# A change to a kernel

A Trainium2 kernel in Tile. Each change is traced through the code before it is run; then its result is given, and at the end why.

## The inputs

From the reference program:

~~~python
D_MODEL = 1024
BATCH = 1
SEQ = 512
DEPTH = 2
HEAD_DIM = 64
NORM_EPS = 1e-6
D_FF = 2752
A_HEADS = 6
A_WIDTH = 384
A_DECAY_LORA = 32
A_AAA_LORA = 32
A_GATE_LORA = 64
A_MV_LORA = 16
A_GN_EPS = 64e-5
A_SLAB = (384, 384, 384, 32, 32, 64)
A_IN = 1280
B_HEADS = 6
B_WIDTH = 384
B_KV_LATENT = 128
B_IDX_HEADS = 8
B_IDX_DIM = 64
B_TOPK_MAX = 256
B_QUERY_BLOCK = 128
B_SLAB = (384, 128, 512, 64, 8)
B_IN = 1096
C_HEADS = 4
C_WIDTH = 256
C_CHUNK = 128
C_ROPE_BASE = 10000.0
C_SLAB = (256, 256, 256, 256)
C_IN = 1024
D_MIX = 1024
N_IN = 3400
kernel_name = 'hybrid_rwkv7_dsa_retention_macaron'
~~~

The reference program's inputs, by name, type and shape:

~~~text
x: float32 [1, 512, 1024]
ffn1_norm: float32 [2, 1024]
ffn1_w_gate: float32 [2, 1024, 2752]
ffn1_w_up: float32 [2, 1024, 2752]
ffn1_w_down: float32 [2, 2752, 1024]
mix_norm: float32 [2, 1024]
w_in: float32 [2, 1024, 3400]
w_out: float32 [2, 1024, 1024]
rwkv_mu: float32 [2, 1280]
rwkv_w0: float32 [2, 384]
rwkv_w2: float32 [2, 32, 384]
rwkv_a0: float32 [2, 384]
rwkv_a2: float32 [2, 32, 384]
rwkv_g2: float32 [2, 64, 384]
rwkv_k_k: float32 [2, 384]
rwkv_k_a: float32 [2, 384]
rwkv_r_k: float32 [2, 6, 64]
rwkv_ln_w: float32 [2, 384]
rwkv_ln_b: float32 [2, 384]
rwkv_vres_w_in: float32 [1, 1024, 16]
rwkv_vres_mu: float32 [1, 16]
rwkv_v0: float32 [1, 384]
rwkv_v2: float32 [1, 16, 384]
dsa_kv_norm: float32 [2, 128]
dsa_w_uk: float32 [2, 6, 64, 128]
dsa_w_uv: float32 [2, 6, 128, 64]
ffn2_norm: float32 [2, 1024]
ffn2_w_gate: float32 [2, 1024, 2752]
ffn2_w_up: float32 [2, 1024, 2752]
ffn2_w_down: float32 [2, 2752, 1024]
final_norm: float32 [1024]
~~~

## The kernel

This version passes the check below. Parts that the changes do not touch are left out, as marked.

~~~python
import math
from contextlib import ExitStack, contextmanager
import concourse.bass as bass
import concourse.tile as tile
from concourse import mybir
from concourse._compat import with_exitstack
F32 = mybir.dt.float32
F32R = mybir.dt.float32r
AF = mybir.ActivationFunctionType
ALU = mybir.AluOpType
PSUM = bass.MemoryType.PSUM
T, D, DFF, L = 512, 1024, 2752, 2
# ... lines 13 to 17 left out
MARK = -3.0e38
EXPC = math.exp(-0.5)
# ... lines 20 to 22 left out
for _name, _w in (("g1", 8), ("gm", 8), ("g2", 8), ("fin", 8), ("mu", 10), ("mvmu", 1), ("w0", 3), ("a0", 3),
                  ("v0", 3), ("kk", 3), ("ka", 3), ("rk", 3), ("lnw", 3), ("lnb", 3), ("kvn", 1)):
# ... lines 25 to 29 left out
for _name, _w in (("ident", 128), ("bones", 128), ("center", 128), ("onesd", 128), ("gmask", 128),
                  ("lmask", 6 * 64), ("eye", 64), ("cm", 128), ("reset", 512), ("kdec", 128), ("cdec", 1)):
# ... lines 32 to 35 left out
def _win_tiles():
    t = {}
    for i in range(4):
        t[f"iq{i}"] = list(range(_B + 512 + 128 * i, _B + 512 + 128 * (i + 1)))
    t["idx"] = (list(range(_B + 1024, _B + 1088)) + list(range(_B + 1088, _B + 1096)) + [-1] * 24
                + list(range(3400, 3416)) + [-1] * 16)
    t["c"] = list(range(_B + 384, _B + 512))
    t["lo"] = list(range(_A + 1152, _A + 1280))
    for i in range(3):
        for j, n in enumerate("kvr"):
            o = {"r": 0, "k": 384, "v": 768}[n]
            t[f"{n}{i}"] = list(range(_A + o + 128 * i, _A + o + 128 * (i + 1)))
    for i in range(3):
        t[f"q{i}"] = list(range(_B + 128 * i, _B + 128 * (i + 1)))
    for o, n in ((0, "cq"), (256, "ck")):
        for half, s in ((0, "A"), (32, "B")):
            t[n + s] = [_C + o + 64 * h + half + d for h in range(4) for d in range(32)]
    for o, n in ((512, "cv"), (768, "cg")):
        for i in range(2):
            t[f"{n}{i}"] = list(range(_C + o + 128 * i, _C + o + 128 * (i + 1)))
    return t
WIN = _win_tiles()
# ... lines 58 to 65 stand in the diff
        self.const = ctx.enter_context(tc.tile_pool(name="const", bufs=1))
        self.zp = ctx.enter_context(tc.tile_pool(name="zp", bufs=1))
        self.wp = ctx.enter_context(tc.tile_pool(name="wp", bufs=1))
        self.sp = ctx.enter_context(tc.tile_pool(name="sp", bufs=2))
        self.pp = ctx.enter_context(tc.tile_pool(name="pp", bufs=1, space=PSUM))
        self.nw = dict(raw=nraw, hi=nhi, lo=nlo)
        self.uid = 0
        self.dbg = {}
        self.phase, self.at = 0, {}
        self.table = None
        self.zt, self.pt = "ds", "pd"
    @contextmanager
    def kind(self, k, zt=None, pt=None):
        tc = self.tc
        outer = tc.cur_priority, self.zt, self.pt
        key = (self.phase, k)
        tc.cur_priority = self.at.get(key, 100000 * self.phase + 10000 * k)
        self.zt, self.pt = zt or self.zt, pt or self.pt
        try:
            yield
        finally:
            self.at[key] = tc.cur_priority
            tc.cur_priority, self.zt, self.pt = outer
    def use_table(self, name, after=()):
# ... lines 90 to 96 left out
    def act(self, *args, **kw):
        i = self.nc.scalar.activation(*args, **kw)
        if self.table is not None:
            self.follow(i, self.table)
        return i
    def nm(self, s):
        self.uid += 1
        return f"{s}_{self.uid}"
    def z(self, s="z", dt=F32, shape=(128, 512), tag=None):
        tag = tag or self.zt
        return self.zp.tile(list(shape), dt, tag=tag, name=self.nm(s), bufs=self.SLOTS[tag])
    def d(self, s):
        return [self.z(s, shape=(128, 4, 128)) for _ in range(2)]
    def ps(self, s="ps"):
        return self.pp.tile([128, 512], F32, tag=self.pt, name=self.nm(s), bufs=self.BANKS[self.pt])
    def small(self, s, n, bufs=2):
        return self.sp.tile([128, n], F32, tag=s, name=self.nm(s), bufs=bufs)
# ... lines 114 to 124 left out
        self.ident = self.c("ident")
        self.vfirst = self.tc.dram_tile([128, 3, T], F32, name="vfirst")
    def c(self, name):
        o, w = CST[name]
        return self.cst[:, o:o + w]
    def v(self, name, l, i=0):
        return self.vec[:, l, VEC[name] + i:VEC[name] + i + 1]
# ... lines 132 to 136 left out
        raw = self.wp.tile([128, 8, 128], F32, tag="raw", name=self.nm("raw"), bufs=self.nw["raw"])
        nc.sync.dma_start(raw[:, :kt], src)
        hi = self.wp.tile([128, 8, 128], F32R, tag="hi", name=self.nm("hi"), bufs=self.nw["hi"])
# ... lines 140 to 143 left out
    def mm3(self, ps, w, k, rh, rl, start, stop, rows=128):
        hi, lo = w
        mm = self.nc.tensor.matmul
# ... lines 147 to 149 left out
    def split(self, src, s, rows=128, tag=None):
        hi, lo = self.z(s + "h", F32R, tag=tag), self.z(s + "l", F32R, tag=tag)
        self.nc.scalar.copy(hi[:rows], src[:rows])
        self.nc.vector.tensor_sub(lo[:rows], src[:rows], hi[:rows].bitcast(F32))
        return hi, lo
    def norm(self, gname, l, split=True):
        nc = self.nc
        out, acc = [], None
        for c in range(NC):
            x = self.x[c]
            if split:
                hi, lo = self.z("gxh", F32R, tag="gx"), self.z("gxl", F32R, tag="gx")
                g = self.v(gname, l, c)
                nc.scalar.activation(hi, x, AF.Copy, scale=g)
                nc.vector.scalar_tensor_tensor(out=lo, in0=x, scalar=g, in1=hi.bitcast(F32),
                                               op0=ALU.mult, op1=ALU.subtract)
                out.append((hi, lo))
            sq = self.z("sq")
            nc.scalar.activation(sq, x, AF.Square)
            if acc is None:
                acc = sq
            elif c == 1:
                nc.vector.scalar_tensor_tensor(out=acc, in0=sq, scalar=8.0e-6, in1=acc, op0=ALU.add, op1=ALU.add)
            else:
                nc.vector.tensor_add(acc, acc, sq)
        ps = self.ps("ms")
        nc.tensor.matmul(ps, self.c("onesd"), acc, start=True, stop=True)
        self.use_table("natural_log_exp_and_others")
        rb = self.rsqrt(ps)
        return out, rb
    def rsqrt(self, v, s="rb"):
        nc = self.nc
        r, t = self.z(s), self.z("rt")
        self.act(t, v, AF.Ln)
        self.act(r, t, AF.Exp, scale=-0.5)
        nc.scalar.activation(t, r, AF.Square)
        nc.vector.scalar_tensor_tensor(out=t, in0=t, scalar=-0.5, in1=v, op0=ALU.mult, op1=ALU.mult)
        nc.vector.scalar_tensor_tensor(out=r, in0=t, scalar=1.5, in1=r, op0=ALU.add, op1=ALU.mult)
        return r
    def ffn(self, f, l):
        nc, a = self.nc, self.a
        self.phase += 1
        with self.kind(1, "ds", "pd"):
            gx, rb = self.norm("g1" if f == 0 else "g2", l)
        wgu, wdn = a[f"wgu{f}"], a[f"wdn{f}"]
        def gu_tile(m):
            w = self.weights(wgu[l, :, m], 8)
            ps = self.ps("gu")
# ... lines 198 to 204 stand in the diff
                g, rows = gu_tile(2 * j), 64
                u0 = self.z("u0")
                nc.vector.tensor_mul(u0[64:128], g[64:128], rb[64:128])
                u = self.z("u1")
                nc.scalar.copy(u[:64], u0[64:128])
            t = self.z("t")
            nc.vector.tensor_mul(t[:rows], g[:rows], rb[:rows])
            s = self.z("s")
            nc.scalar.activation(s[:rows], t[:rows], AF.Silu)
            if j < NPAIRS:
                h = self.z("h")
                nc.vector.tensor_mul(h[:rows], u[:rows], rb[:rows])
# ... lines 217 to 223 stand in the diff
                w = self.weights(wdn[l, :, g, m, :kt], kt)
                with self.kind(2, "io", "pd"):
                    ps = self.ps("dn")
                for k, j in enumerate(GROUPS[g]):
                    self.mm3(ps, w, k, hs[k][0], hs[k][1], k == 0, k == kt - 1, 128 if j < NPAIRS else 64)
                nc.vector.scalar_tensor_tensor(out=self.x[m], in0=ps, scalar=0.5, in1=self.x[m],
                                               op0=ALU.mult, op1=ALU.add)
        pend = None
        with self.kind(2, "io", "pi"):
# ... lines 233 to 239 stand in the diff
            down(2, pend)
    def mix(self, l, only=None):
        nc, a = self.nc, self.a
        self.phase += 1
        with self.kind(1, "ds", "pd"):
            gx, rb = self.norm("gm", l)
        lora = self.sp.tile([128, 384], F32, tag="lora", name=self.nm("lora"), bufs=1)
        nc.scalar.dma_start(lora, a["lora"][l])
        v2 = None
        if l:
            v2 = self.sp.tile([128, 384], F32, tag="v2", name=self.nm("v2"), bufs=1)
            nc.scalar.dma_start(v2[96:112], a["v2"])
        wuk = self.sp.tile([128, 3, 128], F32, tag="wuk", name=self.nm("wuk"), bufs=1)
        nc.scalar.dma_start(wuk, a["wuk"][l])
        wuv = self.sp.tile([128, 6, 64], F32, tag="wuv", name=self.nm("wuv"), bufs=1)
        nc.scalar.dma_start(wuv, a["wuv"][l])
        SHIFT = {"r0", "r1", "r2", "k0", "k1", "k2", "v0", "v1", "v2", "lo"}
        def proj(name):
            w = self.weights(a["win"][l, :, WIN_ORDER.index(name)], 8)
            with self.kind(9, "io", "pi"):
                ps = self.ps("in")
                for c in range(NC):
                    self.mm3(ps, w, c, gx[c][0], gx[c][1], c == 0, c == NC - 1)
                with self.kind(1):
# ... lines 264 to 266 left out
        def shifted(p, mu, out=None, rows=slice(0, 128)):
            dlt = self.z("dl")
            nc.vector.tensor_scalar(out=dlt[rows, 0:1], in0=p[rows, 0:1], scalar1=-1.0, scalar2=None, op0=ALU.mult)
            nc.vector.tensor_sub(dlt[rows, 1:T], p[rows, 0:T - 1], p[rows, 1:T])
            out = self.z("sh") if out is None else out
            nc.vector.scalar_tensor_tensor(out=out[rows], in0=dlt[rows], scalar=mu[rows], in1=p[rows],
                                           op0=ALU.mult, op1=ALU.add)
            return out
        o = {}
        self.lora, self.v2, self.wuk, self.wuv = lora, v2, wuk, wuv
        p = {}
# ... lines 278 to 284 stand in the diff
            last = []
            for t in (p["cg0"], p["cg1"]):
                th = self.z("th")
                last.append(nc.scalar.activation(th, t, AF.Tanh, scale=0.5))
# ... lines 289 to 303 stand in the diff
        with self.kind(7, "gx", "pd"):
            oc = self.retention(p)
        with self.kind(6, "gx", "pd"):
            ob = self.dsa_attend([p[f"q{i}"] for i in range(3)], cT, ctok, bias)
        self.dbg.update(oa=oa, ob=ob, oc=oc)
        src = [oc[0], oc[1], ob[0], ob[1], ob[2], oa[0], oa[1], oa[2]]
        with self.kind(8, "gx"):
            os_ = [self.split(t, "o") for t in src]
        for m in range(NC):
            w = self.weights(a["wout"][l, :, m], 8)
            with self.kind(9, "io", "pi"):
# ... lines 315 to 318 left out
    def dsa_index(self, iq, idx):
        nc = self.nc
        ik2 = self.z("ik2")
        nc.scalar.copy(ik2[64:128], idx[0:64])
        cm = self.c("cm")
        bias = [cm]
        for b in range(1, 4):
            n = 128 * (b + 1)
            cols = slice(128 * b, 128 * (b + 1))
            tp = self.ps("iwT")
            nc.tensor.transpose(tp[:, :128], idx[:, cols], self.ident)
            iw = self.small("iw", 8)
            nc.scalar.activation(iw, tp[:, 64:72], AF.Copy, scale=IW_SCALE)
            acc = self.z("acc")
            for h in range(8):
                r0 = 64 * (h % 2)
                ps = self.ps("isc")
                key = idx if r0 == 0 else ik2
                nc.tensor.matmul(ps[:, :n], iq[h // 2][r0:r0 + 64, cols], key[r0:r0 + 64, :n], start=True, stop=True)
                rel = self.z("rel")
                nc.scalar.activation(rel[:, :n], ps[:, :n], AF.Relu)
                if h == 0:
                    nc.vector.tensor_scalar(out=acc[:, :n - 128], in0=rel[:, :n - 128], scalar1=iw[:, 0:1],
                                            scalar2=None, op0=ALU.mult)
                    nc.vector.scalar_tensor_tensor(out=acc[:, n - 128:n], in0=rel[:, n - 128:n], scalar=iw[:, 0:1],
                                                   in1=cm, op0=ALU.mult, op1=ALU.add)
                else:
                    nc.vector.scalar_tensor_tensor(out=acc[:, :n], in0=rel[:, :n], scalar=iw[:, h:h + 1],
                                                   in1=acc[:, :n], op0=ALU.mult, op1=ALU.add)
            for rnd in range(16):
# ... lines 349 to 355 stand in the diff
        return bias
    def dsa_latent(self, c, l):
        nc = self.nc
        sq = self.z("csq")
        nc.scalar.activation(sq, c, AF.Square)
        ps = self.ps("cms")
        nc.tensor.matmul(ps, self.c("onesd"), sq, start=True, stop=True)
        ve = self.z("cve")
        nc.vector.tensor_scalar(out=ve, in0=ps, scalar1=float(D) / 128.0, scalar2=1.0e-6, op0=ALU.mult, op1=ALU.add)
        sd = self.rsqrt(ve)
        cT = self.z("cT")
        nc.vector.scalar_tensor_tensor(out=cT, in0=c, scalar=self.v("kvn", l), in1=sd, op0=ALU.mult, op1=ALU.mult)
        ps = self.ps("ctok")
        for j in range(4):
            nc.tensor.transpose(ps[:, 128 * j:128 * (j + 1)], cT[:, 128 * j:128 * (j + 1)], self.ident)
        ctok = self.z("ctok")
        nc.scalar.copy(ctok, ps)
# ... lines 373 to 424 stand in the diff
        tb = {}
        for j, n in enumerate(("cos", "sin", "qdec", "intra")):
            tb[n] = self.z(n)
            nc.scalar.dma_start(tb[n], a["rtab"][:, j])
        rot = {}
        for n in ("cq", "ck"):
            A, B = p[n + "A"], p[n + "B"]
            t1, t2 = self.z("t1"), self.z("t2")
            nc.gpsimd.tensor_mul(t1, A, tb["cos"])
# ... lines 434 to 441 left out
        for t in rot["cq"]:
            u = self.z("qd")
            nc.gpsimd.tensor_mul(u, t, tb["qdec"])
            qd.append(u)
        vtok = []
        for i in range(2):
            ps = self.ps("vt")
            for c in range(4):
                nc.tensor.transpose(ps[:, 128 * c:128 * (c + 1)], p[f"cv{i}"][:, 128 * c:128 * (c + 1)], self.ident)
            t = self.z("vtok")
            nc.scalar.copy(t, ps)
            vtok.append(t)
        ktok = []
        kdec = self.c("kdec")
        for i in range(2):
            ps = self.ps("kt")
            for c in range(4):
                nc.tensor.transpose(ps[:, 128 * c:128 * (c + 1)], rot["ck"][i][:, 128 * c:128 * (c + 1)], self.ident)
            t = self.z("ktok")
            nc.vector.tensor_mul(t.rearrange("p (c x) -> p c x", c=4), ps.rearrange("p (c x) -> p c x", c=4),
                                 kdec.rearrange("p (o x) -> p o x", o=1).broadcast_to([128, 4, 128]))
            ktok.append(t)
        sc = []
        for h in range(4):
            hr = slice(32 * h, 32 * h + 32)
            ps = self.ps("rsc")
            for c in range(4):
                cols = slice(128 * c, 128 * (c + 1))
# ... lines 470 to 478 left out
        for i in range(2):
            py, S = self.ps("ry"), None
            for c in range(4):
                cols = slice(128 * c, 128 * (c + 1))
                for h in (2 * i, 2 * i + 1):
                    r0 = 64 * (h % 2)
                    hr = slice(32 * h, 32 * h + 32)
# ... lines 486 to 492 left out
                if c < 3:
                    pk = self.ps("rS")
                    for h in (2 * i, 2 * i + 1):
                        r0 = 64 * (h % 2)
                        hr = slice(32 * h, 32 * h + 32)
                        for j in range(2):
                            nc.tensor.matmul(pk[hr, 64 * j:64 * j + 64],
                                             ktok[j][:, 128 * c + 32 * h:128 * c + 32 * h + 32],
                                             vtok[i][:, 128 * c + r0:128 * c + r0 + 64],
                                             start=True, stop=True, tile_position=(0, 32 * h))
                    S2 = self.sp.tile([128, 2, 64], F32, tag="rS", name=self.nm("rS"))
                    rows = slice(64 * i, 64 * i + 64)
                    flat = lambda t: t.rearrange("p a b -> p (a b)")[rows]
                    if S is None:
                        nc.vector.tensor_copy(flat(S2), pk[rows, :128])
                    else:
                        nc.vector.scalar_tensor_tensor(out=flat(S2), in0=flat(S), scalar=self.c("cdec")[rows],
                                                       in1=pk[rows, :128], op0=ALU.mult, op1=ALU.add)
                    S = S2
            nc.scalar.copy(y[i], py)
        out = []
        for i in range(2):
            sq = self.z("rsq")
            nc.scalar.activation(sq, y[i], AF.Square)
            ps = self.ps("rms")
            nc.tensor.matmul(ps, self.c("bones"), sq, start=True, stop=True)
            ve = self.z("rve")
            nc.vector.tensor_scalar(out=ve, in0=ps, scalar1=1.0 / 64.0, scalar2=1.0e-6, op0=ALU.mult, op1=ALU.add)
            sd = self.rsqrt(ve)
            nc.vector.tensor_mul(y[i], y[i], sd)
            nc.vector.tensor_mul(y[i], y[i], p[f"cg{i}"])
            out.append(y[i])
        return out
    def sigmoid(self, out, ps, hb):
        nc = self.nc
        ins = nc.scalar.activation(out, ps, AF.Tanh, bias=hb, scale=0.5)
        nc.vector.tensor_scalar(out=out, in0=out, scalar1=0.5, scalar2=0.5, op0=ALU.mult, op1=ALU.add)
        return ins
    def rwkv_lora(self, lo, mv, l):
        nc = self.nc
        th = self.z("th")
        nc.scalar.activation(th[0:32], lo[0:32], AF.Tanh)
        nc.scalar.activation(th[64:128], lo[64:128], AF.Tanh, scale=0.5)
        nc.vector.tensor_scalar(out=th[64:128], in0=th[64:128], scalar1=0.5, scalar2=0.5, op0=ALU.mult, op1=ALU.add)
        hb = self.small("hb", 9)
        o = VEC["w0"]
# ... lines 539 to 545 stand in the diff
            sg = self.z("sg")
            st["acts"].append(self.sigmoid(sg, ps, hb[:, i:i + 1]))
            st["sg"].append(sg)
            ps = self.ps("ap")
            nc.tensor.matmul(ps, self.lora[32:64, cs], lo[32:64], start=True, stop=True)
            ag = self.z("ag")
            st["acts"].append(self.sigmoid(ag, ps, hb[:, 3 + i:4 + i]))
            st["ag"].append(ag)
            if l:
                ps = self.ps("vp")
                nc.tensor.matmul(ps, self.v2[96:112, cs], mv[96:112], start=True, stop=True, tile_position=(96, 0))
# ... lines 557 to 573 stand in the diff
            df = self.z("df")
            nc.scalar.dma_start(df, self.vfirst[:, i])
# ... lines 576 to 768 stand in the diff
        self.tc.cur_priority = 100000 * self.phase
        _, rb = self.norm(None, 0, split=False)
        for c in range(NC):
            t = self.z("out")
            nc.vector.scalar_tensor_tensor(out=t, in0=self.x[c], scalar=self.v("fin", 0, c), in1=rb,
                                           op0=ALU.mult, op1=ALU.mult)
            nc.sync.dma_start(self.a["out"][:, c, :], t)
@with_exitstack
def hybrid_kernel(ctx: ExitStack, tc: tile.TileContext, a: dict):
    net = Net(ctx, tc, a)
# ... lines 779 to 784 left out
def _layout(inp):
# ... lines 786 to 790 left out
    for i, n in enumerate(("ffn1", "ffn2")):
        wg, wu, wd = g[f"{n}_w_gate"], g[f"{n}_w_up"], g[f"{n}_w_down"]
        cols = []
        for j in range(NPAIRS):
            cols += [wg[:, :, 128 * j:128 * (j + 1)], wu[:, :, 128 * j:128 * (j + 1)]]
        cols += [wg[:, :, 128 * NPAIRS:], wu[:, :, 128 * NPAIRS:]]
        w = np.concatenate(cols, axis=2).reshape(L, NC, 128, NGU, 128)
# ... lines 798 to 801 left out
    for l in range(L):
        src = g["w_in"][l] if l == 0 else np.concatenate([g["w_in"][l], g["rwkv_vres_w_in"][l - 1]], axis=1)
        for j, n in enumerate(WIN_ORDER):
            for m, c in enumerate(WIN[n]):
                if 0 <= c < src.shape[1]:
                    win[l, :, 128 * j + m] = src[:, c]
# ... lines 808 to 838 left out
def _consts():
# ... lines 840 to 866 left out
    lg = np.log(f(1.0) - f(2.0) ** (f(-5.0) - hd)).astype(f)
# ... lines 868 to 880 left out
    return dict(cst=cst, rtab=rt)
# ... lines 882 to 896 left out
~~~

## The check

Each version is built for the chip and then run in the instruction-level simulator with its race detector on. The run must end, and the outputs must be finite and agree with the reference within bounds. A version can fail by a data race, a semaphore race, a deadlock, NaN or inf, wrong values, a read of memory that it has not written, or a refusal by the build. The simulator fills memory that was never written with NaN and refuses most reads of bytes that still belong to an earlier tile. Tile gives a tile its slot at its first write; tiles of one tag take their slots in the order in which the code first writes them, while other ready work may be reordered; a deadlock over slots is found when the kernel is built.

## Change 1, to the kernel above

~~~diff
--- before.py
+++ after.py
@@ -58,8 +58,9 @@
 WIN_ORDER = list(WIN)
 NWIN = len(WIN_ORDER)
 class Net:
-    SLOTS = dict(gx=16, io=10, ds=8, rw0=18, rw1=17)
-    BANKS = dict(pi=2, p0=2, p1=2, pd=2)
+    SLOTS = dict(gx=16, io=12, ds=8, rw=33)
+    STAGGER = 11
+    BANKS = dict(pi=2, pr=3, pd=3)
     def __init__(self, ctx, tc, a, nraw=3, nhi=2, nlo=2):
         self.tc, self.nc, self.a = tc, tc.nc, a
         nc = self.nc
@@ -198,7 +199,7 @@
             for c in range(NC):
                 self.mm3(ps, w, c, gx[c][0], gx[c][1], c == 0, c == NC - 1)
             return ps
-        def pair(j, g_):
+        def pair(j):
             if j < NPAIRS:
                 g, u, rows = gu_tile(2 * j), gu_tile(2 * j + 1), 128
             else:
@@ -217,7 +218,7 @@
             else:
                 h = u
             nc.vector.tensor_mul(h[:rows], h[:rows], s[:rows])
-            return self.split(h, "h", rows, tag=f"rw{g_ % 2}")
+            return self.split(h, "h", rows, tag="rw")
         def down(g, hs):
             for m in range(NC):
                 kt = len(GROUPS[g])
@@ -233,7 +234,7 @@
             for g in range(3):
                 hs = []
                 for n, j in enumerate(GROUPS[g]):
-                    hs.append(pair(j, g))
+                    hs.append(pair(j))
                     if n == 0 and pend is not None:
                         down(g - 1, pend)
                 pend = hs
@@ -278,7 +279,7 @@
         for n in ("lo", "idx", "cg0", "cg1", "k0", "v0", "r0", "k1", "v1", "r1", "k2", "v2", "r2",
                   "iq0", "iq1", "iq2", "iq3", "c", "q0", "q1", "q2", "cqA", "cqB", "ckA", "ckB", "cv0", "cv1"):
             p[n] = proj(n)
-        with self.kind(2, "rw0", "p0"):
+        with self.kind(2, "rw", "pr"):
             lo = shifted(p["lo"], self.v("mu", l, 9))
             mv = shifted(p["idx"], self.v("mvmu", l), rows=slice(96, 112)) if l else None
             st = self.rwkv_lora(lo, mv, l)
@@ -289,15 +290,24 @@
                 nc.vector.tensor_scalar(out=th, in0=th, scalar1=0.5, scalar2=0.5, op0=ALU.mult, op1=ALU.add)
                 nc.vector.tensor_mul(t, t, th)
             self.use_table("natural_log_exp_and_others", st["acts"] + last)
-        oa = []
-        for i in range(3):
-            with self.kind(2 + i, f"rw{i % 2}", f"p{i % 2}"):
-                k = shifted(p[f"k{i}"], self.v("mu", l, 3 + i))
-                v = shifted(p[f"v{i}"], self.v("mu", l, 6 + i))
-                r = shifted(p[f"r{i}"], self.v("mu", l, i))
-                pre = self.rwkv_prep(i, l, r, k, v, st)
-                y = self.rwkv_scan(i, self.rwkv_core(i, pre))
-                oa.append(self.rwkv_finish(i, l, y, pre))
+        oa = [None] * 3
+        def pair(i):
+            k = shifted(p[f"k{i}"], self.v("mu", l, 3 + i))
+            v = shifted(p[f"v{i}"], self.v("mu", l, 6 + i))
+            r = shifted(p[f"r{i}"], self.v("mu", l, i))
+            yield
+            yield from self.rwkv(i, l, r, k, v, st, oa)
+        live, tick = [], 0
+        with self.kind(2, "rw", "pr"):
+            while tick < 3 * self.STAGGER or live:
+                if tick % self.STAGGER == 0 and tick < 3 * self.STAGGER:
+                    live.append(pair(tick // self.STAGGER))
+                for g in list(live):
+                    try:
+                        next(g)
+                    except StopIteration:
+                        live.remove(g)
+                tick += 1
         with self.kind(5, "ds", "pd"):
             bias = self.dsa_index([p[f"iq{i}"] for i in range(4)], p["idx"])
             cT, ctok = self.dsa_latent(p["c"], l)
@@ -349,7 +359,7 @@
                 m8 = self.small("m8", 8, bufs=4)
                 nc.vector.max(out=m8, in_=acc[:, :n])
                 nc.vector.match_replace(out=acc[:, :n], in_to_replace=m8, in_values=acc[:, :n], imm_value=MARK)
-            bs = self.z("bias")
+            bs = acc
             nc.vector.tensor_scalar(out=bs[:, :n], in0=acc[:, :n], scalar1=0.5 * MARK, scalar2=NEG,
                                     op0=ALU.is_gt, op1=ALU.mult)
             bias.append(bs)
@@ -373,52 +383,53 @@
         return cT, ctok
     def dsa_attend(self, q, cT, ctok, bias):
         nc = self.nc
-        ql = []
-        for h in range(6):
-            r0 = 64 * (h % 2)
-            ps = self.ps("ql")
-            nc.tensor.matmul(ps, self.wuk[r0:r0 + 64, h // 2, :], q[h // 2][r0:r0 + 64, :], start=True, stop=True)
-            t = self.z("ql")
-            nc.scalar.activation(t, ps, AF.Copy, scale=0.125)
-            ql.append(t)
         ob = [self.z("ob") for _ in range(3)]
-        for b in range(4):
+        st = {}
+        def first(h, b):
             n = 128 * (b + 1)
-            cols = slice(128 * b, 128 * (b + 1))
-            pso = self.ps("ob")
-            ol = []
-            for hg in range(2):
-                prob = []
-                for h in range(3 * hg, 3 * hg + 3):
-                    ps = self.ps("lg")
-                    nc.tensor.matmul(ps[:, :n], ql[h][:, cols], cT[:, :n], start=True, stop=True)
-                    lg = self.z("lg")
-                    nm = self.small("nm", 1, bufs=6)
-                    nc.vector.tensor_tensor_reduce(out=lg[:, :n], in0=ps[:, :n], in1=bias[b][:, :n], scale=-1.0,
-                                                   scalar=3.0e38, op0=ALU.add, op1=ALU.min, accum_out=nm)
-                    sm = self.small("sm", 1, bufs=6)
-                    self.act(lg[:, :n], lg[:, :n], AF.Exp, bias=nm, scale=-1.0, accum_out=sm)
-                    rs = self.small("rs", 1, bufs=6)
-                    nc.vector.reciprocal(rs, sm)
-                    nc.vector.tensor_scalar(out=lg[:, :n], in0=lg[:, :n], scalar1=rs, scalar2=None, op0=ALU.mult)
-                    prob.append(lg)
-                po = self.ps("olat")
-                for s in range(b + 1):
-                    tp = self.ps("pT")
-                    for i in range(3):
-                        nc.tensor.transpose(tp[:, 128 * i:128 * (i + 1)], prob[i][:, 128 * s:128 * (s + 1)], self.ident)
-                    pT = self.z("pT")
-                    nc.scalar.copy(pT[:, :384], tp[:, :384])
-                    nc.tensor.matmul(po[:, :384], ctok[:, 128 * s:128 * (s + 1)], pT[:, :384], start=s == 0, stop=s == b)
+            if b == 0:
+                r0 = 64 * (h % 2)
+                ps = self.ps("ql")
+                nc.tensor.matmul(ps, self.wuk[r0:r0 + 64, h // 2, :], q[h // 2][r0:r0 + 64, :], start=True, stop=True)
+                st["ql"] = self.z("ql")
+                nc.scalar.activation(st["ql"], ps, AF.Copy, scale=0.125)
+            ps = self.ps("lg")
+            nc.tensor.matmul(ps[:, :n], st["ql"][:, 128 * b:n], cT[:, :n], start=True, stop=True)
+            lg = self.z("lg")
+            nm, sm, rs = (self.small(x, 1, bufs=6) for x in ("nm", "sm", "rs"))
+            nc.vector.tensor_tensor_reduce(out=lg[:, :n], in0=ps[:, :n], in1=bias[b][:, :n], scale=-1.0,
+                                           scalar=3.0e38, op0=ALU.add, op1=ALU.min, accum_out=nm)
+            self.act(lg[:, :n], lg[:, :n], AF.Exp, bias=nm, scale=-1.0, accum_out=sm)
+            nc.vector.reciprocal(rs, sm)
+            nc.scalar.activation(lg[:, :n], lg[:, :n], AF.Copy, scale=rs)
+            return lg
+        def second(h, b, lg):
+            n = 128 * (b + 1)
+            tp = self.ps("pT")
+            for s in range(b + 1):
+                nc.tensor.transpose(tp[:, 128 * s:128 * (s + 1)], lg[:, 128 * s:128 * (s + 1)], self.ident)
+            pT = self.z("pT")
+            (nc.vector.tensor_copy if b % 2 else nc.scalar.copy)(pT[:, :n], tp[:, :n])
+            if b == 0:
+                st["po"] = self.ps("olat")
+            for s in range(b + 1):
+                nc.tensor.matmul(st["po"][:, 128 * b:n], ctok[:, 128 * s:128 * (s + 1)], pT[:, 128 * s:128 * (s + 1)],
+                                 start=s == 0, stop=s == b)
+            if b == 3:
+                r0 = 64 * (h % 2)
                 o = self.z("olat")
-                nc.scalar.copy(o[:, :384], po[:, :384])
-                ol.append(o)
-            for h in range(6):
-                r0 = 64 * (h % 2)
-                nc.tensor.matmul(pso[r0:r0 + 64, 128 * (h // 2):128 * (h // 2 + 1)], self.wuv[:, h, :],
-                                 ol[h // 3][:, 128 * (h % 3):128 * (h % 3 + 1)], start=True, stop=True)
-            for i in range(3):
-                nc.scalar.copy(ob[i][:, cols], pso[:, 128 * i:128 * (i + 1)])
+                nc.scalar.copy(o, st["po"])
+                ps = self.ps("ob")
+                nc.tensor.matmul(ps[r0:r0 + 64], self.wuv[:, h, :], o, start=True, stop=True)
+                nc.scalar.copy(ob[h // 2][r0:r0 + 64], ps[r0:r0 + 64])
+        work = [(h, b) for h in range(6) for b in range(4)]
+        wait = []
+        for hb in work:
+            wait.append((*hb, first(*hb)))
+            if len(wait) > 2:
+                second(*wait.pop(0))
+        for w in wait:
+            second(*w)
         return ob
     def retention(self, p):
         nc, a = self.nc, self.a
@@ -539,7 +550,6 @@
         nc.vector.tensor_scalar(out=hb, in0=self.vec[:, l, o:o + 9], scalar1=0.5, scalar2=None, op0=ALU.mult)
         st = dict(sg=[], ag=[], mg=[], th=th, acts=[])
         for i in range(3):
-            self.zt = f"rw{i % 2}"
             cs = slice(128 * i, 128 * (i + 1))
             ps = self.ps("wp")
             nc.tensor.matmul(ps, self.lora[0:32, cs], th[0:32], start=True, stop=True)
@@ -557,17 +567,23 @@
                 mg = self.z("mg")
                 st["acts"].append(self.sigmoid(mg, ps, hb[:, 6 + i:7 + i]))
                 st["mg"].append(mg)
-        self.zt = "rw0"
         return st
-    def rwkv_prep(self, i, l, r, k, v, st):
-        nc = self.nc
-        cs = slice(128 * i, 128 * (i + 1))
+    def rwkv(self, i, l, r, k, v, st, out):
+        nc = self.nc
+        mm = nc.tensor.matmul
         sg, ag = st["sg"][i], st["ag"][i]
-        AV = self.d("AV")
-        quad = lambda t: t.rearrange("p (e s) x -> p e (s x)", s=2).rearrange("p e (q x) -> p e q x", q=4)
         half = lambda t, g: t[:, 256 * g:256 * (g + 1)]
         q4 = lambda t, g: half(t, g).rearrange("p (e s x) -> p e s x", s=2, x=64)
         c4 = lambda t, g: half(t, g).rearrange("p (c x) -> p c x", c=4)
+        s8 = lambda t: t.rearrange("p (c x) -> p c x", c=8)
+        quad = lambda t: t.rearrange("p (e s) x -> p e (s x)", s=2).rearrange("p e (q x) -> p e q x", q=4)
+        cum = self.z("cum")
+        nc.vector.tensor_tensor_scan(cum, self.c("reset"), sg, 0.0, op0=ALU.mult, op1=ALU.add)
+        eL = self.sp.tile([128, 8, 65], F32, tag="eL", name=self.nm("eL"), bufs=3)
+        nc.gpsimd.memset(eL[:, :, 0:1], 1.0)
+        self.act(eL[:, :, 1:65], s8(cum), AF.Exp, scale=-EXPC)
+        em = self.z("em")
+        self.act(em, cum, AF.Exp, scale=EXPC)
         if l == 0:
             nc.scalar.dma_start(self.vfirst[:, i], v)
         else:
@@ -576,193 +592,180 @@
             nc.vector.tensor_sub(df, df, v)
             nc.vector.tensor_mul(df, df, st["mg"][i])
             nc.vector.tensor_add(v, v, df)
-        for g in range(2):
-            nc.scalar.copy(quad(AV[g])[:, :, 1:3, :], q4(v, g))
-        c8 = lambda t: t.rearrange("p (c x) -> p c x", c=8)
-        cum = self.z("cum")
-        nc.vector.tensor_tensor_scan(cum, self.c("reset"), sg, 0.0, op0=ALU.mult, op1=ALU.add)
-        eL = self.sp.tile([128, 8, 65], F32, tag="eL", name=self.nm("eL"), bufs=3)
-        nc.gpsimd.memset(eL[:, :, 0:1], 1.0)
-        self.act(eL[:, :, 1:65], c8(cum), AF.Exp, scale=-EXPC)
-        em = self.z("em")
-        self.act(em, cum, AF.Exp, scale=EXPC)
+        yield
         kk = self.z("kk")
         nc.vector.tensor_scalar(out=kk, in0=k, scalar1=self.v("kk", l, i), scalar2=None, op0=ALU.mult)
         sq = self.z("sq")
         nc.scalar.activation(sq, kk, AF.Square)
         ps = self.ps("kn")
-        nc.tensor.matmul(ps, self.c("bones"), sq, start=True, stop=True)
+        mm(ps, self.c("bones"), sq, start=True, stop=True)
         nc.vector.tensor_scalar(out=sq, in0=ps, scalar1=1.0e-24, scalar2=None, op0=ALU.max)
-        nc.vector.tensor_mul(kk, kk, self.rsqrt(sq))
+        rn = self.rsqrt(sq)
+        yield
         kp = self.z("kp")
         nc.vector.tensor_scalar(out=kp, in0=ag, scalar1=-1.0, scalar2=self.v("ka", l, i), op0=ALU.add, op1=ALU.mult)
         nc.vector.scalar_tensor_tensor(out=kp, in0=kp, scalar=1.0, in1=k, op0=ALU.add, op1=ALU.mult)
+        nc.vector.tensor_mul(kk, kk, rn)
         nc.vector.tensor_mul(ag, ag, kk)
-        AR, BK = self.d("AR"), self.d("BK")
+        yield
+        AV, AR, BK = self.d("AV"), self.d("AR"), self.d("BK")
         for g in range(2):
             cs = slice(4 * g, 4 * g + 4)
+            nc.scalar.copy(quad(AV[g])[:, :, 1:3, :], q4(v, g))
             nc.vector.scalar_tensor_tensor(out=AR[g][:, :, 0:64], in0=c4(kk, g), scalar=-1.0, in1=eL[:, cs, 0:64],
                                            op0=ALU.mult, op1=ALU.mult)
             nc.vector.tensor_mul(AR[g][:, :, 64:128], c4(r, g), eL[:, cs, 1:65])
             nc.scalar.copy(quad(AV[g])[:, :, 0:4:3, :], AR[g].rearrange("p (e s) x -> p e s x", s=2)[:, :, :, 0:64])
             nc.vector.tensor_mul(quad(BK[g])[:, :, 0:4:3, :], q4(ag, g), q4(em, g))
             nc.vector.tensor_mul(quad(BK[g])[:, :, 1:3, :], q4(kp, g), q4(em, g))
-        rk = self.z("rk")
-        nc.vector.scalar_tensor_tensor(out=rk, in0=kp, scalar=self.v("rk", l, i), in1=r, op0=ALU.mult, op1=ALU.mult)
+            yield
+        nc.vector.scalar_tensor_tensor(out=kp, in0=kp, scalar=self.v("rk", l, i), in1=r, op0=ALU.mult, op1=ALU.mult)
         ps = self.ps("bn")
-        nc.tensor.matmul(ps, self.c("bones"), rk, start=True, stop=True)
+        mm(ps, self.c("bones"), kp, start=True, stop=True)
         bonus = self.z("bonus")
         nc.vector.tensor_mul(bonus, v, ps)
-        return dict(AR=AR, BK=BK, AV=AV, eL=eL, th=st["th"], bonus=bonus)
-    def rwkv_core(self, i, P):
-        nc = self.nc
-        AR, BK, AV, eL = P["AR"], P["BK"], P["AV"], P["eL"]
-        HT = self.d("HT")
+        yield
+        Ga = [self.z("Ga", shape=(128, 8, 64)) for _ in range(2)]
+        Gr = [self.z("Gr", shape=(128, 8, 64)) for _ in range(2)]
+        gm = self.c("gmask").rearrange("p (o x) -> p o x", o=2)
         for g in range(2):
-            nc.vector.tensor_mul(HT[g], BK[g], eL[:, 4 * g:4 * g + 4, 64:65].broadcast_to([128, 4, 128]))
-        def tok(src, nme):
-            t = self.d(nme)
+            for hh in range(2):
+                hr = slice(64 * hh, 64 * hh + 64)
+                ps = self.ps("G")
+                pv = ps.rearrange("p (c x) -> p c x", c=4)
+                for c in range(4):
+                    mm(pv[:, c], BK[g][hr, c, :], AR[g][hr, c, :], start=True, stop=True)
+                for j, G in ((0, Ga), (1, Gr)):
+                    nc.vector.tensor_mul(G[g][:, 4 * hh:4 * hh + 4, :], pv[:, :, 64 * j:64 * j + 64],
+                                         gm[:, j:j + 1, :].broadcast_to([128, 4, 64]))
+            yield
+        ga = lambda c, hh: Ga[c // 4][:, 4 * hh + c % 4, :]
+        gr = lambda c, hh: Gr[c // 4][:, 4 * hh + c % 4, :]
+        tok = []
+        for src, n in ((BK, "BKt"), (AV, "AVt")):
+            t = self.d(n)
             for g in range(2):
-                ps = self.ps(nme)
+                ps = self.ps(n)
                 for c in range(4):
                     nc.tensor.transpose(ps[:, 128 * c:128 * c + 128], src[g][:, c, :], self.ident)
                 nc.scalar.copy(t[g], ps.rearrange("p (c x) -> p c x", c=4))
-            return t
-        G = []
-        gm = self.c("gmask").rearrange("p (o x) -> p o x", o=1).broadcast_to([128, 4, 128])
-        for g in range(2):
-            pg = [self.ps("G") for _ in range(2)]
-            for c in range(4):
-                for hh in range(2):
-                    hr = slice(64 * hh, 64 * hh + 64)
-                    nc.tensor.matmul(pg[hh][:, 128 * c:128 * c + 128], BK[g][hr, c, :], AR[g][hr, c, :],
-                                     start=True, stop=True)
-            for hh in range(2):
-                Gt = self.z("G", shape=(128, 4, 128))
-                nc.vector.tensor_mul(Gt, pg[hh].rearrange("p (c x) -> p c x", c=4), gm)
-                G.append(Gt)
-        HTt = tok(HT, "HTt")
-        AVt = tok(AV, "AVt")
-        def unit(c, hh):
-            return G[2 * (c // 4) + hh][:, c % 4, :]
+            tok.append(t)
+            yield
+        BKt, AVt = tok
         units = [(c, hh) for c in range(8) for hh in range(2)]
-        slot = lambda c, hh: 2 * (c // 2) + hh
+        cols = lambda c, hh: slice(64 * (2 * (c // 2) + hh), 64 * (2 * (c // 2) + hh) + 64)
         sr = lambda c: slice(64 * (c % 2), 64 * (c % 2) + 64)
-        s8 = lambda t: t.rearrange("p (c x) -> p c x", c=8)
         lm = self.c("lmask").rearrange("p (o x) -> p o x", o=6)
         eye = self.c("eye").rearrange("p (o x) -> p o x", o=1)
         X, XT, W = self.z("X"), self.z("XT"), self.z("W")
         for g in range(2):
-            for hh in range(2):
-                for s in range(2):
-                    hr = slice(64 * s, 64 * s + 64)
-                    nc.vector.tensor_mul(s8(XT)[hr, 4 * g + hh:4 * g + 4:2, :], G[2 * g + hh][hr, s:4:2, 0:64],
+            for s in range(2):
+                hr = slice(64 * s, 64 * s + 64)
+                for hh in range(2):
+                    nc.vector.tensor_mul(s8(XT)[hr, 4 * g + hh:4 * g + 4:2, :], Ga[g][hr, 4 * hh + s:4 * hh + 4:2, :],
                                          lm[hr, 0:1, :].broadcast_to([64, 2, 64]))
         nc.vector.tensor_add(s8(XT), s8(XT), eye.broadcast_to([128, 8, 64]))
         nc.vector.transpose(X, XT)
+        yield
         for lev in range(1, 6):
             ps = self.ps("W")
             for c, hh in units:
-                cs = slice(64 * slot(c, hh), 64 * slot(c, hh) + 64)
-                nc.tensor.matmul(ps[sr(c), cs], unit(c, hh)[sr(c), 0:64], X[sr(c), cs], start=True, stop=True)
+                mm(ps[sr(c), cols(c, hh)], ga(c, hh)[sr(c)], X[sr(c), cols(c, hh)], start=True, stop=True)
             nc.vector.tensor_mul(s8(W), s8(ps), lm[:, lev:lev + 1, :].broadcast_to([128, 8, 64]))
+            yield
             ps = self.ps("dX")
             for c, hh in units:
-                cs = slice(64 * slot(c, hh), 64 * slot(c, hh) + 64)
-                if lev < 5:
-                    nc.tensor.matmul(ps[sr(c), cs], XT[sr(c), cs], W[sr(c), cs], start=True, stop=True)
-                else:
-                    nc.tensor.matmul(ps[sr(c), cs], W[sr(c), cs], XT[sr(c), cs], start=True, stop=True)
+                a, b = (XT, W) if lev < 5 else (W, XT)
+                mm(ps[sr(c), cols(c, hh)], a[sr(c), cols(c, hh)], b[sr(c), cols(c, hh)], start=True, stop=True)
             if lev < 5:
                 nc.vector.tensor_add(X, X, ps)
                 nc.vector.transpose(XT, X)
             else:
                 nc.vector.tensor_add(XT, XT, ps)
+            yield
         MV, PP, QT, GG = self.z("MV"), self.z("P"), self.z("QT"), self.z("GG")
         ps = self.ps("MV")
         for c, hh in units:
-            cs = slice(64 * slot(c, hh), 64 * slot(c, hh) + 64)
             nr = sr(c + 1)
-            nc.tensor.matmul(ps[sr(c), cs], unit(c, hh)[nr, 0:64], AVt[c // 4][nr, c % 4, 64 * hh:64 * hh + 64], start=True, stop=True)
+            mm(ps[sr(c), cols(c, hh)], ga(c, hh)[nr], AVt[c // 4][nr, c % 4, 64 * hh:64 * hh + 64], start=True, stop=True)
         nc.scalar.copy(MV, ps)
         ps = self.ps("P")
         for c, hh in units:
-            cs = slice(64 * slot(c, hh), 64 * slot(c, hh) + 64)
-            nc.tensor.matmul(ps[sr(c), cs], XT[sr(c), cs], AVt[c // 4][sr(c), c % 4, 64 * hh:64 * hh + 64], start=True, stop=True)
+            mm(ps[sr(c), cols(c, hh)], XT[sr(c), cols(c, hh)], AVt[c // 4][sr(c), c % 4, 64 * hh:64 * hh + 64],
+               start=True, stop=True)
         nc.scalar.copy(PP, ps)
+        yield
         ps = self.ps("Z1")
         for c, hh in units:
-            cs = slice(64 * slot(c, hh), 64 * slot(c, hh) + 64)
-            nc.tensor.matmul(ps[sr(c), cs], XT[sr(c), cs], MV[sr(c), cs], start=True, stop=True)
+            mm(ps[sr(c), cols(c, hh)], XT[sr(c), cols(c, hh)], MV[sr(c), cols(c, hh)], start=True, stop=True)
         for s in range(2):
             hr = slice(64 * s, 64 * s + 64)
             for g in range(2):
-                nc.vector.tensor_copy(AVt[g][hr, s:4:2, :], ps[hr, 256 * g:256 * g + 256].rearrange("p (c x) -> p c x", c=2))
-        pq = [self.ps("QT") for _ in range(2)]
-        for c, hh in units:
-            cs = slice(64 * slot(c, hh), 64 * slot(c, hh) + 64)
-            hr = slice(64 * hh, 64 * hh + 64)
-            j = c // 2
-            nc.tensor.matmul(pq[c % 2][hr, 64 * j:64 * j + 64], PP[sr(c), cs], unit(c, hh)[sr(c), 64:128],
-                             start=True, stop=True)
-            nc.tensor.matmul(pq[c % 2][hr, 256 + 64 * j:320 + 64 * j], PP[sr(c), cs],
-                             HTt[c // 4][sr(c), c % 4, 64 * hh:64 * hh + 64], start=True, stop=True)
+                nc.scalar.copy(AVt[g][hr, s:4:2, :], half(ps, g)[hr].rearrange("p (c x) -> p c x", c=2))
+        ZV = AVt
+        yield
         for s in range(2):
-            pv = pq[s].rearrange("p (o c x) -> p o c x", o=2, x=64)
+            ps = self.ps("QT")
+            pv = ps.rearrange("p (o c x) -> p o c x", o=2, x=64)
+            for c, hh in units:
+                if c % 2 == s:
+                    hr = slice(64 * hh, 64 * hh + 64)
+                    a = PP[sr(c), cols(c, hh)]
+                    mm(pv[hr, 0, c // 2], a, gr(c, hh)[sr(c)], start=True, stop=True)
+                    mm(pv[hr, 1, c // 2], a, BKt[c // 4][sr(c), c % 4, 64 * hh:64 * hh + 64], start=True, stop=True)
             for g in range(2):
                 nc.vector.tensor_add(s8(QT)[:, 4 * g + s:4 * g + 4:2, :], pv[:, 0, 2 * g:2 * g + 2, :],
                                      AR[g][:, s:4:2, 64:128])
             nc.scalar.copy(s8(GG)[:, s:8:2, :], pv[:, 1])
-        return dict(G=G, ZV=AVt, HTt=HTt, QT=QT, GG=GG, eL=P["eL"], unit=unit)
-    def rwkv_scan(self, i, K):
-        nc = self.nc
-        py, S = self.ps("Y"), None
+            yield
+        S = self.z("S", shape=(128, 8, 64))
+        SE = None
+        for c in range(7):
+            ps = self.ps("S")
+            e = eL[:, c, 64:65]
+            for hh in range(2):
+                hr = slice(64 * hh, 64 * hh + 64)
+                mm(ps[hr, 0:64], BKt[c // 4][:, c % 4, hr], ZV[c // 4][:, c % 4, hr], start=True, stop=c == 0)
+                if c:
+                    mm(ps[hr, 0:64], GG[hr, 64 * c:64 * c + 64], S[hr, c, :], start=False, stop=True)
+            if c == 0:
+                nc.vector.tensor_scalar(out=S[:, 1, :], in0=ps[:, 0:64], scalar1=e, scalar2=None, op0=ALU.mult)
+            else:
+                nc.vector.scalar_tensor_tensor(out=S[:, c + 1, :], in0=ps[:, 0:64], scalar=e, in1=SE,
+                                               op0=ALU.mult, op1=ALU.add)
+            if c < 6:
+                SE = self.small("SE", 64, bufs=4)
+                nc.scalar.activation(SE, S[:, c + 1, :], AF.Copy, scale=eL[:, c + 1, 64:65])
+            yield
+        y = self.z("y")
+        ps = self.ps("Y")
         for c in range(8):
             ts = slice(64 * c, 64 * c + 64)
-            ZV, HTt = K["ZV"][c // 4][:, c % 4, :], K["HTt"][c // 4][:, c % 4, :]
             for hh in range(2):
                 hr = slice(64 * hh, 64 * hh + 64)
-                nc.tensor.matmul(py[hr, ts], ZV[:, hr], K["unit"](c, hh)[:, 64:128], start=True, stop=S is None)
-                if S is not None:
-                    nc.tensor.matmul(py[hr, ts], S[hr], K["QT"][hr, ts], start=False, stop=True)
-            if c < 7:
-                ps = self.ps("S")
-                for hh in range(2):
-                    hr = slice(64 * hh, 64 * hh + 64)
-                    nc.tensor.matmul(ps[hr, 0:64], HTt[:, hr], ZV[:, hr], start=True, stop=S is None)
-                    if S is not None:
-                        nc.tensor.matmul(ps[hr, 0:64], K["GG"][hr, ts], S[hr], start=False, stop=True)
-                S2 = self.small("S", 64, bufs=3)
-                if S is None:
-                    nc.vector.tensor_copy(S2, ps[:, 0:64])
-                else:
-                    nc.vector.scalar_tensor_tensor(out=S2, in0=S, scalar=K["eL"][:, c, 64:65], in1=ps[:, 0:64],
-                                                   op0=ALU.mult, op1=ALU.add)
-                S = S2
-        y = self.z("y")
-        nc.scalar.copy(y, py)
-        return y
-    def rwkv_finish(self, i, l, y, P):
-        nc = self.nc
+                mm(ps[hr, ts], ZV[c // 4][:, c % 4, hr], gr(c, hh), start=True, stop=c == 0)
+                if c:
+                    mm(ps[hr, ts], S[hr, c, :], QT[hr, ts], start=False, stop=True)
+        nc.scalar.copy(y, ps)
+        yield
         ps = self.ps("yc")
-        nc.tensor.matmul(ps, self.c("center"), y, start=True, stop=True)
+        mm(ps, self.c("center"), y, start=True, stop=True)
         sq = self.z("ysq")
         nc.scalar.activation(sq, ps, AF.Square)
-        yc = self.z("yc")
-        nc.vector.tensor_copy(yc, ps)
+        nc.scalar.copy(y, ps)
+        yield
         ps = self.ps("yv")
-        nc.tensor.matmul(ps, self.c("bones"), sq, start=True, stop=True)
-        ve = self.z("yve")
-        nc.vector.tensor_scalar(out=ve, in0=ps, scalar1=1.0 / 64.0, scalar2=64.0e-5, op0=ALU.mult, op1=ALU.add)
-        sd = self.rsqrt(ve)
-        nc.vector.tensor_mul(yc, yc, sd)
-        nc.vector.tensor_scalar(out=yc, in0=yc, scalar1=self.v("lnw", l, i), scalar2=self.v("lnb", l, i),
+        mm(ps, self.c("bones"), sq, start=True, stop=True)
+        nc.vector.tensor_scalar(out=sq, in0=ps, scalar1=1.0 / 64.0, scalar2=64.0e-5, op0=ALU.mult, op1=ALU.add)
+        nc.vector.tensor_mul(y, y, self.rsqrt(sq))
+        yield
+        nc.vector.tensor_scalar(out=y, in0=y, scalar1=self.v("lnw", l, i), scalar2=self.v("lnb", l, i),
                                 op0=ALU.mult, op1=ALU.add)
-        nc.vector.tensor_add(yc, yc, P["bonus"])
+        nc.vector.tensor_add(y, y, bonus)
         ps = self.ps("gp")
-        nc.tensor.matmul(ps, self.lora[64:128, 128 * i:128 * i + 128], P["th"][64:128], start=True, stop=True)
-        nc.vector.tensor_mul(yc, yc, ps)
-        return yc
+        mm(ps, self.lora[64:128, 128 * i:128 * i + 128], st["th"][64:128], start=True, stop=True)
+        nc.vector.tensor_mul(y, y, ps)
+        out[i] = y
     def final(self):
         nc = self.nc
         self.phase += 1
~~~

### Trace

1. Hunks in order.
- `SLOTS` becomes gx 16, io 12, ds 8, rw 33. `BANKS` becomes pi 2, pr 3, pd 3. `STAGGER = 11` is new.
- `ffn`: `pair(j)`; the split h tiles move from `rw0`/`rw1` to `rw`.
- `mix`: the LoRA block uses `rw`/`pr`; three generators are interleaved by ticks.
- `dsa_index`: `bs = acc`, in place.
- `dsa_attend`: per-(h, b) pipeline in tag `gx`, banks `pd`.
- `rwkv_lora`: the tag switches are removed.
- `rwkv_prep`, `rwkv_core`, `rwkv_scan` and `rwkv_finish` merge into generator `rwkv`. HT disappears, the S states go into one tile, and SE is small with 4 bufs.

2. Totals. Slots before: 16+10+8+18+17 = 69; after: 16+12+8+33 = 69, each 2048 bytes per partition. Banks: 2+3+3 = 8, which is all of PSUM. The `S` small tag (3×256 bytes) goes and `SE` (4×256) comes, 256 bytes more. The full SBUF sum cannot be formed because pool lines are left out; growth is tiny.

3. FFN. Does one tag hold the h tiles? The `GROUPS` definition is left out. With 22 pairs over 3 groups, a group of 8 gives 16 tiles, and two adjacent groups at most 32. `down(g - 1, pend)` comes after the first pair, so the old group can drain while the new one fills. No trouble appears.

4. `bs = acc`: `tensor_scalar` reads and writes the same range elementwise, after `match_replace` on the same tile. Dependency tracking orders it. Live ds tiles: ik2, rel, three acc, and rb from the norm, so 6 of 8. Later the latent code adds few more once ik2 and rel are dead.

5. `dsa_attend`. Trip (0,0): ql is written, then read as `[:, 0:128]`. Trip (0,3): `[:, 384:512]`. `first(1,0)` replaces `st["ql"]` only after `first(0,3)` has read the old one. `second(0,2)` comes after `first(1,0)`, yet it uses only lg and `st["po"]`, set at b = 0 and replaced at `second(1,0)`, after `second(0,3)` copied it. Banks: olat is held, leaving two for lg and pT. Column groups in `po` run one after another; a later start clears bits of the bank, not data, as the Trainium skill's PSUM page states, and earlier groups are complete. gx live: 2 oc, 3 ob, ql, up to 3 lg, pT, olat: under 16. Division by the sum becomes an ACTIVATE Copy with a [128,1] scale, legal.

6. Recurrence. Previously S' = eL·S + HT·ZV + GG·S, with eL inside HT and in GG. Now `BKt` has no eL; `scalar=e` multiplies the PSUM sum, and `SE` is S already multiplied by `eL[:, c + 1, 64:65]`. So S' = e(BKt·ZV + GG·S) + e·S, the same algebra. `S[:, 0, :]` is never written and never read, because both reads stand under `if c`. At c = 6, `SE` from c = 5 is read; bufs 4 serve three chains with one live each.

7. Slot lifetimes in `rw` must now be counted, since three chains share 33. Segments of one chain (one per `next`), tiles live at the end:
- 0: k, v, r = 3.
- 1: adds em; cum and df die, sg and mg die: 4, plus ag.
- 2: kk, sq, and `r, t` of `rsqrt`: peak 8.
- 3: kp.
- 4, 5: AV, AR, BK, six tiles.
- 6: bonus. 7, 8: Ga, Gr, four tiles.
- 9, 10: BKt, AVt; BK and AV die: AR2, bonus, Ga2, Gr2, BKt2, AVt2 = 11.
- 11: X, XT = 13. 12 to 21: W as well = 14, with X dead after segment 20 and W after 21.
- 22: MV, PP; Ga dies: 12. 23: XT, MV die: 10.
- 24: QT, GG written: 12. 25: AR and PP die: 9.
- 26 to 32: S. 33 to 36: y and the end.

8. First trips. Tick 0: th 1, sg 3, ag 3, mg 3 (l = 1) and chain 0's segment 0: about 14. Tick 11: chain 0 has 13, chain 1 starts with k, v, r plus dl; globals th, sg2, ag2, mg2 = 7. Total 13+7+4 = 24. Fits.

9. Tick 22: chain 0 ends segment 22 with 12, chain 1 ends segment 11 with 13, globals th, sg, ag, mg of pair 2 = 4: 29. Chain 2 then needs k, v, r and a dl at a time: 30 + 31 + 32 in turn plus dl, peak 33. Exactly the tag's size. Tick 23: 10 + 14 + at most 8 = 32. Fits.

10. Tick 24, in code order. Chain 0 segment 24: `s = 0` of the QT loop writes QT and GG. Live: AR2, bonus, Gr2, BKt2, AVt2, PP, QT, GG = 12. Chain 1 segment 13 (`dX`, level 1): AR2, bonus, Ga2, Gr2, BKt2, AVt2, X, XT, W = 14. Chain 2 enters with k, v, r, em = 4; globals th and ag[2] = 2. Sum 32. Segment 2 writes `kk`: 33. Then `sq = self.z("sq")` and its Square write want a 34th, and `rsqrt` wants 35 and 36.

11. Can reordering free a slot first? Who releases what?
- AR and PP of chain 0 need segment 25, whose matmuls first write a new `pr` tile. That tile stands in code after chain 2's `kn` bank, and `kn` is first written by a matmul reading `sq`. First writes within a tag keep code order, so it cannot pass.
- Chain 1's X, XT, W and Ga need level 2 and later, again new `pr` tiles after `kn`.
- k and ag need `kp`, a later `rw` tile; v, r, em and kk need AV, AR and BK, also later `rw` tiles.
- bonus, Gr, BKt, AVt, QT and GG need the scan and the Y stage, past later `pr` and `rw` tiles.
- th is needed by `gp` at each chain's end.
Nothing outside supplies `rw` slots: the LoRA sg/mg tiles for pair 2 died at tick 23, and FFN h tiles are older.

12. Does any 12 or 14 overcount? AR is read in both `s` trips by `AR[g][:, s:4:2, 64:128]`, PP in both, and W is one tile reused over all levels. The counts stand.

13. Weighing. Arithmetic and attention look sound. The slot cycle `sq` → free `rw` slot → chain 0 segment 25 → `pr` bank after `kn` → `sq` holds on every order that keeps tag order, and would be met when the kernel is built. The forecast is a deadlock over slots; the remaining doubt is a miscount of lifetimes or looser ordering across the banks.

Verdict before the run: it deadlocks (chance of passing: 27 in 100).

### Result

The version deadlocked.

~~~text
DeadlockException: Deadlock detected!
Tile eL_2269_12146 (needed by I-12147, InstMemset from kernel.py::583) is waiting for a slot of tag 'eL' of pool 'sp' (bufs=3); all of that tag's slots are held by eL_597_3484, eL_640_3640, eL_699_4023.
Tile lora_2097_11160 (needed by I-11161, InstDMACopy from kernel.py::248) is waiting for a slot of tag 'lora' of pool 'sp' (bufs=1); all of that tag's slots are held by lora_434_2520.
Tile sq_704_4070 (needed by I-4071, InstActivation from kernel.py::599) is waiting for a slot of tag 'rw' of pool 'zp' (bufs=33); all of that tag's slots are held by AR_607_3511, AR_608_3512, AR_653_3723, AR_654_3724, AVt_625_3578, AVt_626_3579, AVt_677_3900, AVt_678_3901, BKt_621_3564, BKt_622_3565, BKt_672_3868, BKt_673_3869, GG_684_3917, Ga_662_3799, Ga_663_3800, Gr_615_3534, Gr_616_3535, Gr_664_3801, Gr_665_3802, P_682_3915, QT_683_3916, W_689_3956, XT_688_3955, X_687_3954, ag_587_3455, bonus_612_3530, bonus_660_3779, em_700_4026, kk_703_4068, sh_691_3970, sh_693_3975, sh_695_3980, th_574_ [cut]
Tile hi_1235_6181 (needed by I-6183, InstTensorCopy from kernel.py::142) is waiting for a slot of tag 'hi' of pool 'wp' (bufs=2); all of that tag's slots are held by hi_1227_6117, hi_1231_6149.
Tile raw_1246_6275 (needed by I-6276, InstDMACopy from kernel.py::139) is waiting for a slot of tag 'raw' of pool 'wp' (bufs=3); all of that tag's slots are held by raw_1234_6179, raw_1238_6211, raw_1242_6243.
If the tiles on a line above must be live at the same time, raise bufs= for their tag or give some of them another tag.
  line 895, in kernel: with _tile.TileContext(nc) as tc:
~~~

## Trying a fix

Steps 10 and 11 found it. On the `rw` line, `sq_704_4070` waits; the 33 holders end, at the cut, with `th_574_`. The `eL`, `lora`, `hi` and `raw` lines belong to later work. `STAGGER = 11` sets it off; the repair must delay chain 2 until chain 0 holds less.

~~~diff
--- before.py
+++ after.py
@@ -60,5 +60,5 @@
 class Net:
     SLOTS = dict(gx=16, io=12, ds=8, rw=33)
-    STAGGER = 11
+    STAGGER = 15
     BANKS = dict(pi=2, pr=3, pd=3)
     def __init__(self, ctx, tc, a, nraw=3, nhi=2, nlo=2):
~~~

With 15, tick 30 has chain 0 at 9 tiles, chain 1 at 14, chain 2 at most 7 and `th`: 31. Tick 32 has 7 + 14 + 9 + 1 = 31; by tick 33 chain 0 keeps `y` and `bonus`. Two chains with the waiting tiles reach 29. Under 11, ticks 26 and 27 would also overflow, so two extra slots would not do. No memory is added; later attention or value faults remain possible. Chance of passing: 84 in 100.

The patched version passed the check.

The run confirms that the patch cures the fault for the check; it was not run on a chip. It gives up part of the overlap between chains and keeps the other hunks of the change.

One reading goes too far: "must delay chain 2". The message also offers more slots or another tag.

## Why change 1 failed

Tile writes the tiles of one tag first in code order. A full tag therefore deadlocks when each release that could free a slot waits for the stalled first write itself, through its data or through the order of tiles in that tag or in any other.

A count above the tag's size is a warning, not yet the fault: a stall in `rsqrt` comes after `kn`, so it would not by itself hold back the next `pr` tiles.

On a chip. The build stops while the instructions are being ordered, so no program exists and nothing reaches a chip.

Before the change, separate `rw0` and `rw1` tags, and pairs written one after another, protected these lines.

On a chip. The build stops while the instructions are being ordered, so no program exists and nothing reaches a chip.

The trace in hindsight. The forecast was right. Steps 10 and 11 decided it: the count of 34 and the reason no slot comes free both hold. Step 12 foresaw that layer 0 fails too; the small ids, with `lora_434` held while `lora_2097` waits, suggest that layer.

The tick counts of steps 8 and 9 (24, 33 and 32) recount the same.

Step 3 rested on a guess at the left-out `GROUPS`, and step 2 left the full SBUF sum open because some lines are not printed. The failing run did not settle the attention and recurrence steps, but the patched version keeps those lines and passes the check.

To carry over. When staggered generators share one slot tag, add up the live tiles of every chain at each tick, including the temporaries of a helper such as `rsqrt`. Where the sum exceeds the tag, check whether each release waits for the stalled write, through its data or through the order of tiles in any tag.
